# A change to a kernel

A Trainium2 kernel in raw Bass. Each change is traced through the code before it is run; then its result is given, and at the end why.

## The inputs

From the reference program:

~~~python
D_MODEL = 1024
BATCH = 1
SEQ = 512
DEPTH = 2
CTX_LEN = 256
GRID_W = 64
N_MIXERS = 2
N_HEADS = 8
HEAD_DIM = 64
V_DIM = 2 * HEAD_DIM
QK_WIDTH = N_HEADS * 2 * HEAD_DIM
V_WIDTH = N_HEADS * V_DIM
ROPE_THETA = 10000.0
ROPE_PAIRS = HEAD_DIM // 4
N_FOURIER_GROUPS = 4
FOURIER_GROUP = D_MODEL // N_FOURIER_GROUPS
D_FF = 2816
N_MOD = 9
Q_BLOCK = 128
EPS = 1e-6
N_ATTN_LAYERS = (DEPTH + N_MIXERS - 1) // N_MIXERS
N_FOURIER_LAYERS = DEPTH // N_MIXERS
DEPTH_2 = 1
NSA_HEADS = 8
NSA_KV_HEADS = 2
NSA_GROUP = NSA_HEADS // NSA_KV_HEADS
SWA_HEADS = 8
SWA_KV_HEADS = 2
SWA_GROUP = SWA_HEADS // SWA_KV_HEADS
NSA_WIDTH = NSA_HEADS * HEAD_DIM
SWA_WIDTH = SWA_HEADS * HEAD_DIM
NSA_KV_WIDTH = NSA_KV_HEADS * HEAD_DIM
SWA_KV_WIDTH = SWA_KV_HEADS * HEAD_DIM
CMP_LEN = 32
CMP_STRIDE = 16
CMP_HIDDEN = 256
SLC_LEN = 64
SLC_TOPK = 8
NSA_WINDOW = 256
SLC_QUERY_CHUNK = 64
SWA_WINDOW = 128
BAND_BLOCK = 128
N_GROUPS = 4
EXPERTS_PER_GROUP = 8
EXPERT_TOPK = 2
EXPERT_FF = 256
def setup_inputs(seed=0):
    out = dict(first_inputs(seed))
    for name, value in second_inputs(seed + 1).items():
        if name != "x":
            out[name + "_2"] = value
    return out
def setup_inputs(seed=0):
    import zlib
    import numpy as np
    out = dict(_drawn_inputs(seed))
    spreads = {}
    factors = {'attn_q_g': 4.855,
     'attn_k_g': 4.042,
     'attn_lam_q1': 3.201,
     'attn_lam_k1': 3.914,
     'attn_lam_q2': 3.43,
     'attn_lam_k2': 5.482,
     'norm_mix_g_2': 4.053,
     'cmp_pos_k_2': 6.729,
     'b_group_2': 27.456,
     'b_expert_2': 20.81,
     'norm_final_g_2': 8.048,
     'cmp_pos_v_2': 5.382,
     'sinks_2': 8.0,
     'norm_ffn_g_2': 5.878}
    for name, (base, spread) in spreads.items():
        noise = np.random.default_rng([zlib.crc32(name.encode()), seed]).standard_normal(out[name].shape)
        drawn = base * np.exp(spread * noise) if base else spread * noise
        out[name] = jnp.asarray(drawn.astype(out[name].dtype))
    for name, factor in factors.items():
        out[name] = (out[name] * factor).astype(out[name].dtype)
    return out
~~~

## The kernel

This version passes the check below. Parts that the changes do not touch are left out, as marked.

~~~python
from contextlib import ExitStack
import numpy as np
import concourse.bass as bass
from concourse import mybir
F32 = mybir.dt.float32
F32R = mybir.dt.float32r
ALU = mybir.AluOpType
ACT = mybir.ActivationFunctionType
AX_X = mybir.AxisListType.X
ds = bass.ds
P = 128
D = 1024
KD = D // P
NX = 512
NY = 256
NT = NX + NY
FF = 2816
KF = FF // P
NMOD = 9
# ... lines 20 to 30 left out
HEADS = 8
HD = 64
KT = NT // P
LAMBDA_INIT = 0.2
SLOTS = 3
SLOT = 2 * KD * P
# ... lines 37 to 39 left out
        self.sem = ctx.enter_context(nc.semaphore(name))
        self.at = 0
class Ring:
    def __init__(self, ctx, nc):
        self.buf = ctx.enter_context(nc.sbuf_tensor("weights", [P, SLOTS, SLOT], F32))
        self.landed = [ctx.enter_context(nc.semaphore(f"slab_landed{s}")) for s in range(SLOTS)]
        self.used = [ctx.enter_context(nc.semaphore(f"slab_used{s}")) for s in range(SLOTS)]
# ... lines 47 to 64 left out
def build(nc, io, ctx):
    def sb(name, shape, at=ctx, dtype=F32):
        return at.enter_context(nc.sbuf_tensor(name, shape, dtype))
    def count(name):
        return Count(ctx, nc, name)
    ring = Ring(ctx, nc)
    ring_at = nc.sbuf_base - SLOTS * SLOT * 4
    ps = ctx.enter_context(nc.psum_tensor("ps", [P, 8, 512], F32))
# ... lines 73 to 75 left out
    eps = sb("eps", [P, 1])
    mods = [sb(f"mods{i}", [P, NMOD * KD, 2 - i]) for i in range(2)]
    mod_gain = [sb(f"mod_gain{i}", [P, 3, KD, 2 - i]) for i in range(2)]
    bmod = sb("bmod", [P, NMOD * KD, 2])
    normg = sb("normg", [P, 3 * KD, 2])
# ... lines 81 to 84 left out
    ident = sb("ident", [P, P])
# ... lines 86 to 104 left out
    warm = sb("warm", [P, 1])
# ... lines 106 to 109 left out
    def placed(name, at, shape, dtype=F32):
# ... lines 111 to 119 left out
    def load_expert(sync, j, gate_up=True, down=True):
# ... lines 121 to 128 left out
    def stage_buffers(tag, which=("big", "work"), own=None):
# ... lines 130 to 140 left out
        cond_row = work[:, 6 * D:8 * D].rearrange("p (c k) -> p c k", c=2)
        return own
    loaded = count("inputs_loaded")
    tables = count("tables_landed")
# ... lines 145 to 150 left out
    const_set = count("constants_set")
    silu_done = count("condition_silu")
    mod_landed = [count(f"mod_weights_landed{b}") for b in range(2)]
    mod_summed = count("mod_sums")
    mod_used = [count(f"mod_stored{b}") for b in range(2)]
    small_landed = count("mod_tables_landed")
# ... lines 157 to 169 left out
    in_low = count("input_low_part")
# ... lines 171 to 199 left out
    nm = {n: count("norm_" + n) for n in ("squared", "summed", "sums", "rooted", "spread", "early_high",
                                          "early_low")}
    def clear_squares(vector, cols):
        vector.memset(square_sum[:, 0:cols], 0.0).then_inc(nm["summed"].sem, 1)
    def square_tile(scalar, i, x, cols):
        scalar.wait_ge(nm["summed"].sem, i + (nm["summed"].at + 1))
        scalar.activation(last_square[:, 0:cols], x, ACT.Square).then_inc(nm["squared"].sem, 1)
    def add_square(vector, i, cols):
        vector.wait_ge(nm["squared"].sem, i + (nm["squared"].at + 1))
        vector.wait_ge(nm["summed"].sem, i + (nm["summed"].at + 1))
        vector.tensor_tensor(square_sum[:, 0:cols], square_sum[:, 0:cols], last_square[:, 0:cols], ALU.add)\
            .then_inc(nm["summed"].sem, 1)
# ... lines 212 to 222 stand in the diff
        mm.then_inc(nm["sums"].sem, 1)
    def spread_roots(pe, cols):
        pe.wait_ge(nm["rooted"].sem, nm["rooted"].at + 2)
        for j in range(cols // P):
            mm = pe.matmul(ps[:, 6 + j // 4, j % 4 * P:(j % 4 + 1) * P], inverse[:, 1, j:j + 1].to_broadcast([P, P]), ident[:],
                           start=True, stop=True)
            if j in (3, cols // P - 1):
                mm.then_inc(nm["spread"].sem, 1)
    def token_roots(scalar, cols):
        scalar.wait_ge(nm["sums"].sem, nm["sums"].at + 1)
        scalar.activation(inverse[:, 0, 0:cols // P], token_sums[:, 0:cols // P], ACT.Sqrt, bias=eps[:, 0:1], scale=1.0 / D)\
            .then_inc(nm["rooted"].sem, 1)
    def invert_roots(vector, cols):
        vector.wait_ge(nm["rooted"].sem, nm["rooted"].at + 1)
        vector.reciprocal(inverse[:, 1, 0:cols // P], inverse[:, 0, 0:cols // P]).then_inc(nm["rooted"].sem, 1)
    def spread_row(c):
        return ps[:, 6, :] if c == 0 else ps[:, 7, 0:NY]
    def normed(streams):
        for name, n in (("sums", 1), ("rooted", 2), ("spread", streams)):
            nm[name].at += n
# ... lines 243 to 251 left out
    def early_low(gpsimd, w_high, w_low):
# ... lines 253 to 256 left out
                                     quarter(w_high[:, s, :], c).bitcast(F32), ALU.subtract).then_inc(nm["early_low"].sem, 1)
            gpsimd.wait_ge(nm["early_low"].sem, nm["early_low"].at + 4 * s + 4)
# ... lines 259 to 281 left out
    def sum_mod(vector, i, b, tile, n, landed, sums):
        conds = 2 - i
        vector.wait_ge(mod_landed[b].sem, landed)
        for j in range(n):
            for c in range(conds):
                last = c == conds - 1
# ... lines 288 to 292 left out
        vector.wait_ge(mod_summed.sem, sums)
        at = ds(tile, n)
        vector.tensor_tensor(mods[i][:, at, :], mod_sum[:, b, 0:n, 0:conds], bmod[:, at, 0:conds], ALU.add)\
            .then_inc(mod_used[b].sem, 1)
    def gains_of_mods(vector, i, norms, gates):
        for b in range(2):
            vector.wait_ge(mod_used[b].sem, mod_used[b].at)
        for j in norms:
            a = (3 * j + 1) * KD
            step(vector.scalar_tensor_tensor(mod_gain[i][:, j], mods[i][:, a:a + KD, :], 1.0,
                                             normg[:, j * KD:(j + 1) * KD, 0:2 - i], ALU.add, ALU.mult))
        halve(vector, i, gates)
    def halve(vector, i, gates):
        for j in gates:
            g = mods[i][:, j * KD:(j + 1) * KD, :]
            step(vector.tensor_scalar(g, g, 0.5, None, ALU.mult))
        steps_done(vector)
# ... lines 310 to 316 stand in the diff
        w = [sb(f"first_mod{c}", [P, KD, n], own) for c, n in enumerate(parts)]
        line = [sb(f"first_mod_line{c}", [P, n], own) for c, n in enumerate(parts)]
        sm = {n: count("start_" + n) for n in ("x", "product", "line", "turned", "mods")}
        xs = xy[:]
        with nc.Block() as block:
            @block.sync
# ... lines 323 to 363 stand in the diff
                vector.memset(eps[:], EPS).then_inc(const_set.sem, 1)
                open_counts(vector, hidden_low + act_done + added + mod_used + [mod_summed])
# ... lines 366 to 389 stand in the diff
                scalar.wait_ge(loaded.sem, 16)
                scalar.activation(cond[:], cond[:], ACT.Silu).then_inc(silu_done.sem, 1)
                scalar.wait_ge(sm["x"].sem, 16)
# ... lines 393 to 406 stand in the diff
        @block.sync
        def _(sync):
            for dst, src, landed in loads:
                sync.dma_start(dst, src).then_inc(landed.sem, 16)
# ... lines 411 to 429 left out
        def _(vector):
            invert_roots(vector, NX)
            vector.wait_ge(nm["spread"].sem, nm["spread"].at + 1)
            for k in range(KD):
                vector.scalar_tensor_tensor(h[:, k, 0:NX], xy[:, k, 0:NX], gain[:, k, 0:1], spread_row(0), ALU.mult, ALU.mult)\
                    .then_inc(scaled.sem, 1)
            vector.wait_ge(scaled.sem, c0 + KD)
        normed(1)
# ... lines 438 to 453 stand in the diff
                    item(ph, t, 0)
                    split(ph, t + 1, 0)
                    item(ph, t, 1)
            split(ph, turns - 1, 1)
            item(ph, turns - 1, 0)
            if j + 1 < len(phases):
# ... lines 460 to 466 stand in the diff
        h_high, h_low = (sb(f"h_{p}{tag}", [P, KD, cols], own, F32R) for p in ("high", "low"))
        scratch = sb("scratch" + tag, [P, 7 * D], own)
        full = scratch[:, 0:KD * cols].rearrange("p (k n) -> p k n", k=KD)
        streams = STREAMS[:2 if cols > NX else 1]
        ns = len(streams)
        cuts = FF_PARTS[2 - ns]
        a_high, a_low = (sb(f"hidden_{p}{tag}", [P, cuts[0], cols], own, F32R) for p in ("high", "low"))
        w_high, w_low = (sb(f"weights_{p}{tag}", [P, 2, SLOT], own, F32R) for p in ("high", "low"))
        dturns = KD // 2
        phases = []
        n = first = 0
        for c, tiles in enumerate(cuts):
            phases.append(("gate_up", tiles // 2, n, first // 2, tiles, io[name + "_gu"], first, (0, SLOT)))
# ... lines 480 to 484 left out
        n0 = list(ring.n)
        names = (high_done, slab_done, silu_g, act_done, hidden_high, hidden_low, added)
        b0, c0, s0, a0, e0, o0, r0 = ([c.at for c in cs] for cs in names)
        if mod is not None:
            conds, per = 2 - mod, sum(MOD_TURN[mod])
            at = [0, MOD_TURN[mod][0] * D, per * D, (per + conds) * D]
            mod_w = [scratch[:, at[b]:at[b + 1]].rearrange("p (a k) -> p a k", k=D) for b in range(2)]
            cond_row = scratch[:, at[2]:at[3]].rearrange("p (c k) -> p c k", k=D)
            first_tile = 0 if mod else MOD_BEFORE[0]
            w0 = [c.at for c in mod_used]
            l0 = [c.at for c in mod_landed]
            m0 = mod_summed.at
            t0, k0 = small_landed.at, silu_done.at
# ... lines 498 to 504 stand in the diff
            load_mod(sync, mod, b, u * per + (first_tile + 3 * b), MOD_TURN[mod][b])
        def sum_mod_turn(vector, b, u):
            n, before = MOD_TURN[mod][b], 3 * b
            sum_mod(vector, mod, b, u * per + (first_tile + before), n, u * 16 + (l0[b] + 16),
                    u * (per * conds) + (m0 + (before + n) * conds))
        def gate_up(s, j, c):
            return ps[:, 3 * s + j, :] if c == 0 else ps[:, 3 * s + 2, j * NY:(j + 1) * NY]
        def down(s, c):
            return ps[:, 3 * s + 2, :] if ns == 1 else ps[:, 3 * s + c, 0:streams[c][1]]
# ... lines 514 to 536 stand in the diff
                    if j + 1 < len(phases):
                        w, slab0, (left, right) = phases[j + 1][5:8]
                        prefetch(sync, [(s, w[i, slab0 + s, :, left:right]) for s in range(2)],
                                 [n + n1 + turns for n in n0])
                prefetch(sync, nxt, [n + slabs_of_slot for n in n0])
            @block.tensor
            def _(pe):
# ... lines 544 to 553 left out
                def slab(ph, t, s, first):
                    kind, turns, n1, turn0, tiles = ph[:5]
                    def input_ready(k):
                        if k % 2 == 0:
                            pe.wait_ge(nm["early_low"].sem, l1 + k // 2 + 1)
# ... lines 559 to 589 left out
                    else:
                        pe.wait_ge(added[s].sem, t * ns + (r0[s] + turn0 * ns))
                        for c, (a, n) in enumerate(streams):
                            mm = three(down(s, c), lambda w, f: w[:, s, f * P:(f + 1) * P],
# ... lines 594 to 601 stand in the diff
                        if ns > 1 and kind == "gate_up" and n1 > 0:
                            pe.wait_ge(added[s].sem, r0[s] + (n1 - turn0) * ns)
                        elif ns > 1 and kind == "down":
                            pe.wait_ge(act_done[s].sem, a0[s] + (n1 - turn0) * ns)
# ... lines 606 to 611 left out
            def _(scalar):
                def split(ph, t, s):
                    n = ph[7][1] - ph[7][0]
                    scalar.wait_ge(ring.landed[s], t * 16 + 16 * (n0[s] + ph[2] + 1))
                    scalar.wait_ge(slab_done[s].sem, t + (c0[s] + ph[2]))
                    scalar.activation(w_high[:, s, 0:n], ring.buf[:, s, 0:n], ACT.Copy).then_inc(high_done[s].sem, 1)
                def item(ph, t, s):
                    kind, turn0 = ph[0], ph[3]
                    if kind == "gate_up":
                        scalar.wait_ge(slab_done[s].sem, t + (c0[s] + ph[2] + 1))
                        scalar.wait_ge(hidden_low[s].sem, t + (o0[s] + turn0))
                        for c, (a, n) in enumerate(streams):
                            scalar.activation(tmp[:, s, a:a + n], gate_up(s, 0, c), ACT.Silu).then_inc(silu_g[s].sem, 1)
                        scalar.wait_ge(act_done[s].sem, t * ns + (a0[s] + (turn0 + 1) * ns))
                        scalar.sem_inc(room_act.sem, 1)
# ... lines 627 to 633 stand in the diff
                def before(j):
                    if j == 0 and mod is not None:
                        scalar.wait_ge(small_landed.sem, t0 + 48)
# ... lines 637 to 643 stand in the diff
                    for k in range(KD):
                        scalar.wait_ge(scaled.sem, z0 + c * KD + k + 1)
                        scalar.activation(h_high[:, k, a:a + n], full[:, k, a:a + n], ACT.Identity,
                                          bias=shift[:, k, c:c + 1]).then_inc(in_high.sem, 1)
# ... lines 648 to 654 left out
            def _(vector):
                def split(ph, t, s):
                    n = ph[7][1] - ph[7][0]
                    vector.wait_ge(high_done[s].sem, t + (b0[s] + ph[2] + 1))
                    vector.tensor_tensor(w_low[:, s, 0:n], ring.buf[:, s, 0:n], w_high[:, s, 0:n].bitcast(F32),
                                         ALU.subtract).then_inc(ring.used[s], 1)
                def item(ph, t, s):
                    kind, turn0 = ph[0], ph[3]
                    if kind == "gate_up":
                        for c, (a, n) in enumerate(streams):
                            vector.wait_ge(silu_g[s].sem, t * ns + (s0[s] + turn0 * ns + c + 1))
                            vector.tensor_tensor(tmp[:, s, a:a + n], gate_up(s, 1, c), tmp[:, s, a:a + n], ALU.mult)\
                                .then_inc(act_done[s].sem, 1)
                        vector.wait_ge(hidden_high[s].sem, t + (e0[s] + turn0 + 1))
                        at = ds(t * 2 + s, 1)
# ... lines 670 to 676 stand in the diff
                        for c, (a, n) in enumerate(streams):
                            x = xy[:, ds(t * 2 + s, 1), a:a + n].rearrange("p a n -> p (a n)")
# ... lines 679 to 685 stand in the diff
                        vector.wait_ge(silu_done.sem, k0 + 1)
                    if j == 1 and mod == 0:
                        for s in range(2):
                            vector.wait_ge(mod_used[s].sem, w0[s] + phases[0][1])
                        halve(vector, 0, (2,))
                    if j == 2 and mod == 1:
                        for s in range(2):
# ... lines 693 to 705 stand in the diff
                        if k < KD:
                            vector.scalar_tensor_tensor(full[:, k, a:a + n], xy[:, k, a:a + n], gain[:, k, c:c + 1],
                                                        spread_row(c), ALU.mult, ALU.mult).then_inc(scaled.sem, 1)
                        if k > 0:
                            done = c * KD + k
                            vector.wait_ge(scaled.sem, z0 + done)
                            vector.wait_ge(in_high.sem, h0 + done)
                            vector.scalar_tensor_tensor(h_low[:, k - 1, a:a + n], full[:, k - 1, a:a + n],
# ... lines 714 to 723 stand in the diff
            small_landed.at += 48
            silu_done.at += 1
        for c in norm_names:
# ... lines 727 to 735 left out
    def store_output(block, dst, first):
        @block.sync
        def _(sync):
            for k in range(KD):
                sync.wait_ge(scaled.sem, first + k + 1)
# ... lines 741 to 747 left out
    def first_mixer(nxt):
        gain, shift, gate = mod_gain[0][:, 1], chunk(0, 3), chunk(0, 5)
# ... lines 750 to 755 left out
        Q = placed("Q", 32 * K1, [P, HEADS, NX])
        K = placed("K", 48 * K1, [P, HEADS, NT])
# ... lines 758 to 766 left out
        split = {}
        for name, at in homes.items():
# ... lines 769 to 784 left out
        n0 = list(ring.n)
# ... lines 786 to 791 left out
        def spread(pe, bank, n, hd, rows):
# ... lines 793 to 800 left out
            eng.wait_ge(fm["w_high"].sem, i + 1)
# ... lines 802 to 808 left out
        with nc.Block() as block:
# ... lines 810 to 823 left out
            def _(pe):
# ... lines 825 to 835 left out
                def square_sums(i):
                    pe.wait_ge(fm["evacuated"].sem, i + 1)
                    hd = i % HEADS
                    first, last = hd == 0, hd == HEADS - 1
# ... lines 840 to 845 left out
                def turn_head(i):
# ... lines 847 to 850 left out
                    T, rows = (Q, rows_q) if which == 0 else (K, rows_k)
# ... lines 852 to 858 left out
                    pe.wait_ge(fm["in_low"].sem, k + 1)
# ... lines 860 to 862 left out
                            mm.then_inc(fm["product"].sem, 1)
# ... lines 864 to 872 left out
                    mm.then_inc(fm["product"].sem, 1)
# ... lines 874 to 881 left out
                        pe.wait_ge(fm["in_low"].sem, 2 * KD)
# ... lines 883 to 885 left out
                    mm.then_inc(fm["product"].sem, 1)
# ... lines 887 to 912 left out
            def _(scalar):
                def w_high(i):
                    s = i // 2 % 2
                    scalar.wait_ge(ring.landed[s], 16 * (n0[s] + i // 4 + 1))
                    if last_use(i) is not None:
                        scalar.wait_ge(fm["product"].sem, last_use(i) + 1)
                    scalar.activation(split[home_of[i]][0], ring.buf[:, s, i % 2 * T1:(i % 2 + 1) * T1], ACT.Copy)\
                        .then_inc(fm["w_high"].sem, 1)
                def evacuate(i):
                    scalar.wait_ge(fm["product"].sem, i + 1)
# ... lines 923 to 933 left out
                def v_split(v):
                    scalar.wait_ge(ring.landed[v % 2], 16 * (n0[v % 2] + 4 + v // 2 + 1))
                    if v < 2:
                        scalar.wait_ge(fm["product"].sem, 15 + v)
                    else:
                        scalar.wait_ge(fm["v_product"].sem, KT * (v - 1))
                    scalar.activation(v_high[v % 2], ring.buf[:, v % 2, :].rearrange("p (k n) -> p k n", k=KD), ACT.Copy)\
# ... lines 941 to 947 stand in the diff
                    scalar.wait_ge(fm["scaled"].sem, c * KD + k + 1)
                    scalar.activation(h_high[:, k, a:a + n], full[:, k, a:a + n], ACT.Identity,
# ... lines 950 to 955 stand in the diff
                for k in range(KD):
                    in_high(k, 1)
                w_high(6)
# ... lines 959 to 994 left out
            def _(gpsimd):
                for i in range(3):
                    w_low(gpsimd, i)
                for i in range(2 * HEADS):
                    hd, which = i % HEADS, i // HEADS
                    T = (Q, K)[which]
# ... lines 1001 to 1004 left out
            def _(vector):
# ... lines 1006 to 1019 left out
                def in_low(k, c):
# ... lines 1021 to 1025 left out
                        .then_inc(fm["in_low"].sem, 1)
                def stream(c, between):
                    a, n = STREAMS[c]
                    vector.wait_ge(nm["spread"].sem, nm["spread"].at + c + 1)
# ... lines 1030 to 1036 left out
                def finish_head(i):
                    hd, which = i % HEADS, i // HEADS
                    T = (Q, K)[which]
# ... lines 1040 to 1101 left out
        tiles = HEADS * QT
        sc = ps[:, 0:4, :].rearrange("p (c b) n -> p c (b n)", c=2)
        tp = ps[:, 4:6, :].rearrange("p b n -> p (b n)")
        n1 = list(ring.n)
# ... lines 1106 to 1126 left out
                def turn(u):
                    pe.wait_ge(fm["differences"].sem, u + 1)
                    if u > 0:
                        pe.wait_ge(fm["turned_copied"].sem, u)
                    for m in range(KT):
                        mm = pe.transpose(tp[:, m * P:(m + 1) * P], pr[u % 2][:, 0, m * P:(m + 1) * P], ident[:])
                    mm.then_inc(fm["turned"].sem, 1)
# ... lines 1134 to 1199 left out
                    scalar.wait_ge(fm["turned"].sem, u + 1)
# ... lines 1201 to 1216 left out
                        scalar.wait_ge(fm["turned"].sem, u - 1)
# ... lines 1218 to 1316 left out
    def project_residual(block, w, src, gate, nxt, ready, experts_ahead=False):
        turns = 2
        n0 = list(ring.n)
# ... lines 1320 to 1396 left out
        t0, p0, w0 = tables.at, [c.at for c in proj_done], [c.at for c in raw_done]
# ... lines 1398 to 1437 left out
        phases = [("queries", 2, 0, F[:, 0:8], HD ** -0.5, ACT.Copy), ("keys", 2, 2, F[:, 8:16], 1.0, ACT.Copy),
                  ("gates", 4, 4, G, 1.0, ACT.Sigmoid)]
        turns = 8
        h_high, h_low = split_h
        w_high, w_low = split_w
        w = io["w_in"]
        n0 = list(ring.n)
        norm_names = (scaled, in_high, in_low)
        z0, h0, j0 = (c.at for c in norm_names)
        l1 = nm["early_low"].at
# ... lines 1448 to 1478 left out
                                pe.wait_ge(nm["early_low"].sem, l1 + k // 2 + 1)
# ... lines 1480 to 1493 left out
                def split(ph, t, s):
                    scalar.wait_ge(ring.landed[s], t * 16 + 16 * (n0[s] + ph[2] + 1))
                    scalar.wait_ge(proj_done[s].sem, t * 2 + (p0[s] + 2 * ph[2]))
                    scalar.activation(w_high[:, s, :], ring.buf[:, s, :], ACT.Copy).then_inc(high_done[s].sem, 1)
# ... lines 1498 to 1519 left out
                def split(ph, t, s):
                    vector.wait_ge(high_done[s].sem, t + (b0[s] + ph[2] + 1))
                    vector.tensor_tensor(w_low[:, s, :], ring.buf[:, s, :], w_high[:, s, :].bitcast(F32),
                                         ALU.subtract).then_inc(ring.used[s], 1)
                invert_roots(vector, NX)
                vector.wait_ge(nm["spread"].sem, nm["spread"].at + 1)
# ... lines 1526 to 1554 left out
        t0, p0, w0, u0, v0 = tables.at, proj_done[0].at, raw_done[0].at, turn_done[0].at, turn_ev[0].at
# ... lines 1556 to 1613 left out
        t0, k0, p0, w0, u0, v0 = (c.at for c in (tables, t1_done[0], proj_done[0], raw_done[0], turn_done[0], turn_ev[0]))
# ... lines 1615 to 1691 left out
        near, first, window = (hbuf[:, KD * NX:], 0, 1152) if t % 2 == 0 else (odd, 0, 1152)
# ... lines 1693 to 1761 left out
            def turn(c):
                u, blks = chunks[c]
                q = u % TT
                if c >= 2:
                    copied_chunk(pe, c - 2)
                for br, a in blks:
                    if br == 0:
                        pe.wait_ge(bm["by_vec"].sem, 2 * (u + 1))
                    else:
                        pe.wait_ge(bm["by_pool"].sem, 6 * u + {3: 2, 1: 4, 2: 6}[br])
                n = 0
                for br, a in blks:
                    for b in range(2):
                        w = min(P, width(br, q))
                        mm = pe.transpose(ps[0:w, 6 + c % 2, n * P:(n + 1) * P], probs(q, b, br)[:, a * P:a * P + w], ident[:])
                        n += 1
                mm.then_inc(bm["turned"].sem, 1)
# ... lines 1779 to 1865 left out
                    vector.wait_ge(bm["turned"].sem, c + 1)
# ... lines 1867 to 1903 left out
                    scalar.wait_ge(bm["turned"].sem, c + 1)
# ... lines 1905 to 1911 left out
        turns = 2
        w = io["w_ab"]
        n0 = list(ring.n)
# ... lines 1915 to 1971 left out
    def route():
        TT = NX // P
        NE, NG, PER = EXPERTS, GROUPS, EXPERTS // GROUPS
# ... lines 1975 to 1977 left out
        wr, rb, rev, base, slot_no, before, slot_table = (dst for dst, _, _ in router_tables())
# ... lines 1979 to 1984 left out
        shift = part(NE)
# ... lines 1986 to 2171 left out
    def experts():
# ... lines 2173 to 2176 left out
        gate = [work[:, 3 * D + b * 2 * P:3 * D + (b + 1) * 2 * P] for b in range(2)]
# ... lines 2178 to 2190 left out
        with nc.Block() as block:
# ... lines 2192 to 2241 left out
                def turn(n):
                    pe.wait_ge(x_landed[n % 2].sem, 16 * (n // 2 + 1))
                    if n > 0:
                        for c in (rows_by_act, rows_by_vec):
                            pe.wait_ge(c.sem, n)
                    for k in range(KD):
                        mm = pe.transpose(rows_ps[:, k * P:(k + 1) * P], xin(n)[:, k * P:(k + 1) * P], ident[:])
                    mm.then_inc(rows_turned.sem, 1)
# ... lines 2250 to 2286 left out
            def _(scalar):
                def turn(n):
                    scalar.wait_ge(rows_turned.sem, n + 1)
                    if n > 0:
                        scalar.wait_ge(hidden_mm.sem, n)
                    scalar.activation(gT[:, 0:KD // 2, :].rearrange("p k n -> p (k n)"), rows_ps[:, 0:HF], ACT.Copy)\
                        .then_inc(rows_by_act.sem, 1)
                def gate_up(n):
# ... lines 2295 to 2307 left out
            def _(vector):
                def turn(n):
                    vector.wait_ge(rows_turned.sem, n + 1)
                    if n > 0:
                        vector.wait_ge(hidden_mm.sem, n)
                    vector.tensor_copy(gT[:, KD // 2:KD, :].rearrange("p k n -> p (k n)"), rows_ps[:, HF:D])\
                        .then_inc(rows_by_vec.sem, 1)
                def gate_up(n):
# ... lines 2316 to 2331 left out
    def combine():
# ... lines 2333 to 2337 left out
        def turned(i):
            return ps[:, 2 * (i % 2):2 + 2 * (i % 2), :].rearrange("p b n -> p (b n)")
        with nc.Block() as block:
# ... lines 2341 to 2351 left out
                    pe.wait_ge(nm["squared"].sem, q0 + i + 1)
# ... lines 2353 to 2374 left out
                        .then_inc(nm["squared"].sem, 1)
            @block.vector
            def _(vector):
# ... lines 2378 to 2383 left out
                def add(i):
                    vector.wait_ge(turn_done[0].sem, u0 + i + 1)
                    cols = xy[:, :, i * P:(i + 1) * P]
# ... lines 2387 to 2396 left out
        added[0].at += TT
    def two(w, a=0):
        return [(s, w[a + s]) for s in range(2)]
# ... lines 2400 to 2406 stand in the diff
    own = stage_buffers("_1")
    with nc.Block() as block:
        norm(block, mod_gain[1][:, 1], chunk(1, 3),
             [(dst, io[name], tables) for dst, name in zip(dft_tables(), ("dft_feature", "dft_token"))])
    F = work[:, 0:KD * NX].rearrange("p (k n) -> p k n", k=KD)
# ... lines 2412 to 2418 left out
    F = big[:, 0:16 * NX].rearrange("p (k n) -> p k n", k=16)
    G = big[:, 16 * NX:32 * NX].rearrange("p (k n) -> p k n", k=16)
    V2 = rope[:].rearrange("p a n -> p (a n)")[:, 0:12 * P].rearrange("p (t n) -> p t n", t=4)
    split = ExitStack()
# ... lines 2423 to 2440 left out
    first = scaled.at
# ... lines 2442 to 2452 left out
def layouts(a):
# ... lines 2454 to 2476 left out
    af, at = 2 * np.pi * (np.outer(f, f) % W) / W, 2 * np.pi * (np.outer(t, t) % NX) / NX
# ... lines 2478 to 2527 left out
    cols = np.concatenate([a["x"][0], a["ctx"][0]]).T
    L["xy"] = cols.reshape(KD, P, NT).transpose(1, 0, 2)
    L["cond_columns"] = np.zeros((P, KD, 32), np.float32)
# ... lines 2531 to 2537 stand in the diff
    L["w_mod"] = a["w_mod"].transpose(0, 2, 1).reshape(2, NMOD * KD, P, D)
    b = a["b_mod"].reshape(2, NMOD * KD, P).transpose(0, 2, 1)
    L["b_mod"] = np.repeat(b[..., None], 2, axis=3)
# ... lines 2541 to 2551 left out
    arrays, io = {}, {}
    for name, a in layouts({k: np.asarray(v) for k, v in inputs.items()}).items():
        arrays[f"in_{name}"] = np.ascontiguousarray(a)
        io[name] = nc.dram_tensor(f"in_{name}", a.shape, F32, kind="ExternalInput").ap()
    for name, rows in (("token_rows", NX), ("pair_rows", 2 * NX)):
        io[name] = nc.dram_tensor(name, (rows, D), F32, kind="Internal").ap()
# ... lines 2558 to 2561 left out
~~~

## The check

Each version is built for the chip and then run in the instruction-level simulator with its race detector on. The run must end, and the outputs must be finite and agree with the reference within bounds. A version can fail by a data race, a semaphore race, a deadlock, NaN or inf, wrong values, a read of memory that it has not written, or a refusal by the build. The simulator fills memory that was never written with NaN and refuses most reads of bytes that still belong to an earlier tile.

## Change 1, to the kernel above

~~~diff
--- before.py
+++ after.py
@@ -212,11 +212,11 @@
     def squares_taken():
         nm["squared"].at += KD
         nm["summed"].at += KD
-    def sum_squares(pe, cols):
-        pe.wait_ge(nm["summed"].sem, nm["summed"].at)
+    def sum_squares(pe, cols, ahead=0):
+        pe.wait_ge(nm["summed"].sem, nm["summed"].at + ahead)
         for j in range(cols // P):
             pe.matmul(token_sums[:, j:j + 1], square_sum[:, j * P:(j + 1) * P], ones[:, 0:1], start=(j == 0), stop=False)
-        pe.wait_ge(nm["squared"].sem, nm["squared"].at)
+        pe.wait_ge(nm["squared"].sem, nm["squared"].at + ahead)
         for j in range(cols // P):
             mm = pe.matmul(token_sums[:, j:j + 1], last_square[:, j * P:(j + 1) * P], ones[:, 0:1], start=False,
                            stop=(j == cols // P - 1))
@@ -310,7 +310,7 @@
     MOD_TURN = ((3, 2), (3, 3))
     MOD_BEFORE = [NMOD * KD - KF // 2 * sum(n) for n in MOD_TURN]
     def start(nxt):
-        parts = [4 * P] * (MOD_BEFORE[0] // 4) + [MOD_BEFORE[0] % 4 * P]
+        parts = [MOD_BEFORE[0] % 4 * P] + [4 * P] * (MOD_BEFORE[0] // 4)
         own = ExitStack()
         cond = sb("cond_columns", [P, KD, 32], own)
         chosen = sb("condition_rows", [P, 2], own)
@@ -323,41 +323,51 @@
             def _(sync):
                 sync.dma_start(cond[:], io["cond_columns"]).then_inc(loaded.sem, 16)
                 sync.dma_start(xs, io["xy"]).then_inc(sm["x"].sem, 16)
-                sync.dma_start(w[0][:], io["w_mod_first"][0, :, :, 0:parts[0]]).then_inc(tables.sem, 16)
-                for dst, name in ((chosen[:], "condition_rows"), (ident[:], "ident")):
-                    sync.dma_start(dst, io[name]).then_inc(small_landed.sem, 16)
-                sync.dma_start(bmod[:], io["b_mod"][0]).then_inc(small_landed.sem, 16)
-                sync.dma_start(normg[:], io["norm_g"][0]).then_inc(small_landed.sem, 16)
                 for c, n in enumerate(parts):
-                    if c > 0:
-                        sync.wait_ge(tables.sem, 16 * c)
-                        sync.dma_start(w[c][:], io["w_mod_first"][c, :, :, 0:n]).then_inc(tables.sem, 16)
+                    if c >= 2:
+                        sync.wait_ge(mod_landed[c % 2].sem, 16 * (c // 2))
+                    sync.dma_start(w[c][:], io["w_mod_first"][c, :, :, 0:n]).then_inc(mod_landed[c % 2].sem, 16)
+                    if c == 0:
+                        for dst, name in ((chosen[:], "condition_rows"), (ident[:], "ident")):
+                            sync.dma_start(dst, io[name]).then_inc(tables.sem, 16)
+                        sync.dma_start(bmod[:], io["b_mod"][0]).then_inc(small_landed.sem, 16)
+                        sync.dma_start(normg[:], io["norm_g"][0]).then_inc(small_landed.sem, 16)
                     if c >= 3:
                         prefetch(sync, nxt[c - 3:c - 2], ring.n)
-                sync.wait_ge(small_landed.sem, 64)
+                sync.wait_ge(small_landed.sem, 32)
+                sync.wait_ge(tables.sem, 32)
             @block.tensor
             def _(pe):
                 open_counts(pe, turn_done + proj_done + slab_done)
                 pe.wait_ge(silu_done.sem, 1)
-                pe.wait_ge(small_landed.sem, 64)
-                def turn(c):
-                    pe.wait_ge(sm["line"].sem, c + 1)
-                    if c >= 2:
-                        pe.wait_ge(sm["mods"].sem, 3 * (c - 1))
-                    for i in range(parts[c] // P):
-                        mm = pe.matmul(ps[:, 5 + c % 2, 2 * i:2 * i + 2], line[c][:, i * P:(i + 1) * P], chosen[:],
-                                       start=True, stop=True)
-                    mm.then_inc(sm["turned"].sem, 1)
-                for c, n in enumerate(parts):
-                    pe.wait_ge(tables.sem, 16 * (c + 1))
+                def product(c):
+                    n = parts[c]
+                    pe.wait_ge(mod_landed[c % 2].sem, 16 * (c // 2 + 1))
                     for half in range(2):
                         for j in range(4):
                             mm = pe.matmul(ps[32 * j:32 * j + 32, c, 0:n], cond[:, 2 * j + half, :], w[c][:, 2 * j + half, :],
                                            start=(half == 0), stop=(half == 1))
                     mm.then_inc(sm["product"].sem, 1)
-                    if c > 0:
-                        turn(c - 1)
-                turn(len(parts) - 1)
+                def turn(c):
+                    pe.wait_ge(sm["line"].sem, c + 1)
+                    for i in range(parts[c] // P):
+                        mm = pe.matmul(ps[:, c, 2 * i:2 * i + 2], line[c][:, i * P:(i + 1) * P], chosen[:],
+                                       start=True, stop=True)
+                    mm.then_inc(sm["turned"].sem, 1)
+                product(0)
+                product(1)
+                pe.wait_ge(tables.sem, 32)
+                turn(0)
+                turn(1)
+                pe.wait_ge(const_set.sem, 2)
+                sum_squares(pe, NT, KD)
+                product(2)
+                spread_roots(pe, NT)
+                turn(2)
+                product(3)
+                turn(3)
+                product(4)
+                turn(4)
             @block.vector
             def _(vector):
                 vector.memset(ones[:], 1.0).then_inc(const_set.sem, 1)
@@ -366,24 +376,24 @@
                 clear_squares(vector, NT)
                 for k in range(KD - 1):
                     add_square(vector, k, NT)
-                vector.wait_ge(small_landed.sem, 64)
-                for c in range(len(parts)):
+                vector.wait_ge(small_landed.sem, 32)
+                vector.wait_ge(sm["turned"].sem, 1)
+                last = MOD_BEFORE[0] - 1
+                vector.tensor_tensor(mods[0][:, last, :], ps[:, 0, 0:2], bmod[:, last, :], ALU.add).then_inc(sm["mods"].sem, 1)
+                for c in range(1, len(parts)):
+                    if c == 2:
+                        invert_roots(vector, NT)
                     vector.wait_ge(sm["turned"].sem, c + 1)
-                    if c == len(parts) - 1:
-                        a = MOD_BEFORE[0] - 1
-                        vector.tensor_tensor(mods[0][:, a, :], ps[:, 5 + c % 2, 0:2], bmod[:, a, :], ALU.add)\
-                            .then_inc(sm["mods"].sem, 1)
-                        continue
-                    both = ps[:, 5 + c % 2, 0:8].rearrange("p (k a c) -> p k a c", k=2, a=2)
+                    both = ps[:, c, 0:8].rearrange("p (k a c) -> p k a c", k=2, a=2)
+                    k = 2 * c - 2
                     for a in range(2):
-                        at = slice(a * KD + 2 * c, a * KD + 2 * c + 2)
+                        at = slice(a * KD + k, a * KD + k + 2)
                         vector.tensor_tensor(mods[0][:, at, :], both[:, :, a, :], bmod[:, at, :], ALU.add)\
                             .then_inc(sm["mods"].sem, 1)
-                    vector.wait_ge(sm["mods"].sem, 3 * c + 2)
-                    vector.scalar_tensor_tensor(mod_gain[0][:, 0, 2 * c:2 * c + 2, :],
-                                                mods[0][:, KD + 2 * c:KD + 2 * c + 2, :], 1.0,
-                                                normg[:, 2 * c:2 * c + 2, :], ALU.add, ALU.mult).then_inc(sm["mods"].sem, 1)
-                vector.wait_ge(sm["mods"].sem, 3 * (len(parts) - 1) + 1)
+                    vector.wait_ge(sm["mods"].sem, 3 * c)
+                    vector.scalar_tensor_tensor(mod_gain[0][:, 0, k:k + 2, :], mods[0][:, KD + k:KD + k + 2, :], 1.0,
+                                                normg[:, k:k + 2, :], ALU.add, ALU.mult).then_inc(sm["mods"].sem, 1)
+                vector.wait_ge(sm["mods"].sem, 3 * len(parts) - 2)
             @block.scalar
             def _(scalar):
                 open_counts(scalar, raw_done + exp_done + turn_ev)
@@ -393,14 +403,18 @@
                 for k in range(KD):
                     square_tile(scalar, k, xs[:, k, :], NT)
                 for c in range(len(parts)):
+                    if c == 2:
+                        token_roots(scalar, NT)
                     scalar.wait_ge(sm["product"].sem, c + 1)
                     scalar.activation(line[c][:], ps[:, c, 0:parts[c]], ACT.Copy).then_inc(sm["line"].sem, 1)
-                scalar.activation(warm[:, 0:1], eps[:], ACT.Sqrt)
         squares_taken()
-        tables.at = 16 * len(parts)
+        normed(2)
+        tables.at = 32
+        for c in range(len(parts)):
+            mod_landed[c % 2].at += 16
         silu_done.at = 1
         loaded.at = 16
-        small_landed.at = 64
+        small_landed.at = 32
         own.close()
     def norm(block, gain, shift, loads=(), experts_ahead=False, summed=False):
         c0, f0 = scaled.at, shifted.at
@@ -438,16 +452,21 @@
         scaled.at += KD
         if shift is not None:
             shifted.at += KD
-    def split_ahead(eng, phases, split, item, before=None, early=False):
+    def split_ahead(eng, phases, split, item, before=None, early=False, pause=None):
         for j, ph in enumerate(phases):
             turns = ph[1]
             if before is not None:
                 before(j)
-            first = 1 if early and j == 0 else 0
-            if first:
+            first = 0
+            if early and j == 0 or pause is not None and j == len(phases) - 1:
+                first = 1
+                if j > 0:
+                    split(ph, 0, 1)
                 item(ph, 0, 0)
                 split(ph, 1, 0)
                 item(ph, 0, 1)
+                if j > 0:
+                    pause()
             if first < turns - 1:
                 with eng.Fori(first, turns - 1) as t:
                     split(ph, t, 1)
@@ -460,7 +479,7 @@
                 split(phases[j + 1], 0, 0)
             item(ph, turns - 1, 1)
     STREAMS = ((0, NX), (NX, NY))
-    def feed_forward(name, i, cols, gain, shift, gate, nxt, mod=None):
+    def feed_forward(name, i, cols, gain, shift, gate, nxt, mod=None, rooted=False):
         nonlocal mod_w, cond_row
         tag = f"_{name}_{i}"
         own = ExitStack()
@@ -498,7 +517,7 @@
             mod_turns = KF // 2 + mod
         norm_names = (scaled, in_high, in_low)
         z0, h0, j0 = (c.at for c in norm_names)
-        x0, l1 = nm["spread"].at, nm["early_low"].at
+        x0, l1 = nm["spread"].at - (ns if rooted else 0), nm["early_low"].at
         def mod_turn(ph):
             return ph[3] + (mod if ph[2] > 0 else 0)
         def load_mod_turn(sync, b, u):
@@ -514,23 +533,38 @@
         with nc.Block() as block:
             @block.sync
             def _(sync):
-                if mod is not None:
-                    sync.wait_ge(in_low.sem, j0 + KD * ns)
-                    sync.dma_start(cond_row, io["cond"][:, 0:conds, :]).then_inc(small_landed.sem, 16)
-                    sync.dma_start(bmod[:], io["b_mod"][mod]).then_inc(small_landed.sem, 16)
-                    sync.dma_start(normg[:], io["norm_g"][mod]).then_inc(small_landed.sem, 16)
+                def load_slab(ph, t, s):
+                    kind, turns, n1, turn0, tiles, w, slab0, (left, right) = ph
+                    sync.wait_ge(ring.used[s], t + (n0[s] + n1 + 1))
+                    slab = w[i, ds(t * 2 + (slab0 + 2 + s), 1), :, left:right].rearrange("a p n -> (a p) n")
+                    sync.dma_start(ring.buf[:, s, 0:right - left], slab).then_inc(ring.landed[s], 16)
                 for j, ph in enumerate(phases):
-                    kind, turns, n1, turn0, tiles, w, slab0, (left, right) = ph
-                    if mod is not None and (kind == "gate_up" or (mod and j == 1)):
+                    kind, turns, n1, turn0 = ph[:4]
+                    first = 0
+                    if j == 0:
+                        first = 1
+                        load_slab(ph, 0, 0)
+                        if mod is not None:
+                            sync.wait_ge(in_low.sem, j0 + KD * ns)
+                            sync.dma_start(cond_row, io["cond"][:, 0:conds, :]).then_inc(small_landed.sem, 16)
+                            sync.dma_start(bmod[:], io["b_mod"][mod]).then_inc(small_landed.sem, 16)
+                            sync.dma_start(normg[:], io["norm_g"][mod]).then_inc(small_landed.sem, 16)
+                            for b in range(2):
+                                sync.wait_ge(mod_used[b].sem, w0[b])
+                                load_mod_turn(sync, b, 0)
+                        load_slab(ph, 0, 1)
+                        if mod is not None:
+                            for b in range(2):
+                                sync.wait_ge(mod_used[b].sem, w0[b] + 1)
+                                load_mod_turn(sync, b, 1)
+                    elif mod is not None and (kind == "gate_up" or (mod and j == 1)):
                         u = mod_turn(ph) if kind == "gate_up" else phases[0][1]
                         for b in range(2):
                             sync.wait_ge(mod_used[b].sem, w0[b] + u)
                             load_mod_turn(sync, b, u)
-                    with sync.Fori(0, turns - 1) as t:
+                    with sync.Fori(first, turns - 1) as t:
                         for s in range(2):
-                            sync.wait_ge(ring.used[s], t + (n0[s] + n1 + 1))
-                            slab = w[i, ds(t * 2 + (slab0 + 2 + s), 1), :, left:right].rearrange("a p n -> (a p) n")
-                            sync.dma_start(ring.buf[:, s, 0:right - left], slab).then_inc(ring.landed[s], 16)
+                            load_slab(ph, t, s)
                             if mod is not None and kind == "gate_up":
                                 sync.wait_ge(mod_used[s].sem, t + (w0[s] + mod_turn(ph) + 1))
                                 load_mod_turn(sync, s, t + (mod_turn(ph) + 1))
@@ -594,8 +628,9 @@
                                        lambda f: (a_high[:, f, a:a + n], a_low[:, f, a:a + n]), tiles,
                                        hidden_ready if first and c == 0 else None)
                     mm.then_inc(slab_done[s].sem, 1)
-                sum_squares(pe, cols)
-                spread_roots(pe, cols)
+                if not rooted:
+                    sum_squares(pe, cols)
+                    spread_roots(pe, cols)
                 for ph in phases:
                     kind, turns, n1, turn0 = ph[:4]
                     for s in range(2):
@@ -627,7 +662,7 @@
                         scalar.activation(a_high[:, ds(t * 2 + s, 1), :].rearrange("p a n -> p (a n)"),
                                           tmp[:, s, 0:cols], ACT.Copy).then_inc(hidden_high[s].sem, 1)
                     elif ph is phases[-1]:
-                        if isinstance(t, int) and s == 1:
+                        if isinstance(t, int) and t == dturns - 1 and s == 1:
                             scalar.activation(warm[:, 0:1], eps[:], ACT.Sqrt)
                         scalar.wait_ge(added[s].sem, t * ns + (r0[s] + (turn0 + 1) * ns))
                         square_tile(scalar, t * 2 + s, xy[:, ds(t * 2 + s, 1), 0:cols].rearrange("p a n -> p (a n)"), cols)
@@ -637,7 +672,8 @@
                         scalar.activation(cond_row, cond_row, ACT.Silu).then_inc(silu_done.sem, 1)
                 for c in range(2):
                     early_high(scalar, w_high, 0, c, n0)
-                token_roots(scalar, cols)
+                if not rooted:
+                    token_roots(scalar, cols)
                 for c in range(2, 4):
                     early_high(scalar, w_high, 0, c, n0)
                 for c, (a, n) in enumerate(streams):
@@ -670,7 +706,7 @@
                         vector.tensor_tensor(a_low[:, at, :].rearrange("p a n -> p (a n)"), tmp[:, s, 0:cols],
                                              a_high[:, at, :].rearrange("p a n -> p (a n)").bitcast(F32), ALU.subtract)\
                             .then_inc(hidden_low[s].sem, 1)
-                        if mod is not None:
+                        if mod is not None and not (mod == 0 and s == 1 and ph is phases[-2] and isinstance(t, int) and t == ph[1] - 1):
                             sum_mod_turn(vector, s, t + mod_turn(ph))
                     else:
                         vector.wait_ge(slab_done[s].sem, t + (c0[s] + ph[2] + 1))
@@ -679,7 +715,7 @@
                             g = gate[:, ds(t * 2 + s, 1), c:c + 1].rearrange("p a n -> p (a n)")
                             vector.scalar_tensor_tensor(x, down(s, c), g, x, ALU.mult, ALU.add)\
                                 .then_inc(added[s].sem, 1)
-                        if ph is phases[-1] and not (isinstance(t, int) and s == 1):
+                        if ph is phases[-1] and not (isinstance(t, int) and t == dturns - 1 and s == 1):
                             add_square(vector, t * 2 + s, cols)
                 def before(j):
                     if j == 0 and mod is not None:
@@ -693,13 +729,16 @@
                             sum_mod_turn(vector, s, phases[0][1])
                     if j == len(phases) - 1:
                         clear_squares(vector, cols)
-                        if mod is not None:
-                            for s in range(2):
-                                mod_landed[s].at += 16 * mod_turns
-                                mod_used[s].at += mod_turns
-                            mod_summed.at += mod_turns * per * conds
-                            gains_of_mods(vector, mod, *(((1, 2), (8,)) if mod == 0 else ((0, 1, 2), (2, 8))))
-                invert_roots(vector, cols)
+                def last_mods():
+                    if mod == 0:
+                        sum_mod_turn(vector, 1, mod_turns - 1)
+                    for s in range(2):
+                        mod_landed[s].at += 16 * mod_turns
+                        mod_used[s].at += mod_turns
+                    mod_summed.at += mod_turns * per * conds
+                    gains_of_mods(vector, mod, *(((1, 2), (8,)) if mod == 0 else ((0, 1, 2), (2, 8))))
+                if not rooted:
+                    invert_roots(vector, cols)
                 for c, (a, n) in enumerate(streams):
                     vector.wait_ge(nm["spread"].sem, x0 + c + 1)
                     for k in range(KD + 1):
@@ -714,10 +753,11 @@
                                                         shift[:, k - 1, c:c + 1], h_high[:, k - 1, a:a + n].bitcast(F32),
                                                         ALU.add, ALU.subtract).then_inc(in_low.sem, 1)
                 vector.wait_ge(in_low.sem, j0 + KD * ns)
-                split_ahead(vector, phases, split, item, before, True)
+                split_ahead(vector, phases, split, item, before, True, None if mod is None else last_mods)
                 for s in range(2):
                     vector.wait_ge(added[s].sem, r0[s] + len(cuts) * dturns * ns)
-        normed(ns)
+        if not rooted:
+            normed(ns)
         split_early()
         squares_taken()
         if mod is not None:
@@ -941,7 +981,7 @@
                         .then_inc(fm["v_high"].sem, 1)
                 w_high(0)
                 token_roots(scalar, NT)
-                for i in range(1, 6):
+                for i in range(1, 3):
                     w_high(i)
                 def in_high(k, c):
                     a, n = STREAMS[c]
@@ -950,6 +990,8 @@
                                       bias=shift[:, k, c:c + 1]).then_inc(fm["in_high"].sem, 1)
                 for k in range(KD):
                     in_high(k, 0)
+                    if k in (0, 2, 4):
+                        w_high(3 + k // 2)
                 scalar.wait_ge(fm["tables_ready"].sem, 1)
                 evacuate(0)
                 evacuate(1)
@@ -2400,7 +2442,7 @@
     def chunk(i, j):
         return mods[i][:, j * KD:(j + 1) * KD, :]
     start(first_gu("ffn1", 0))
-    feed_forward("ffn1", 0, NT, mod_gain[0][:, 0], chunk(0, 0), chunk(0, 2), two(io["w_qk"]), mod=0)
+    feed_forward("ffn1", 0, NT, mod_gain[0][:, 0], chunk(0, 0), chunk(0, 2), two(io["w_qk"]), mod=0, rooted=True)
     first_mixer(first_gu("ffn2", 0))
     feed_forward("ffn2", 0, NX, mod_gain[0][:, 2], chunk(0, 6), chunk(0, 8), first_gu("ffn1", 1), mod=1)
     feed_forward("ffn1", 1, NX, mod_gain[1][:, 0], chunk(1, 0), chunk(1, 2), two(io["w_f"]))
@@ -2531,7 +2573,7 @@
     for j, v in enumerate((a["c"][0], a["c_ctx"])):
         L["cond_columns"][:, :, j] = v.reshape(KD, P).T
     L["condition_rows"] = np.stack([np.arange(P) % 32 == j for j in range(2)], axis=1).astype(np.float32)
-    first = np.arange(2 * KD).reshape(2, KD).T.reshape(-1).tolist() + [2 * KD] * 4
+    first = [2 * KD] * 4 + np.arange(2 * KD).reshape(2, KD).T.reshape(-1).tolist()
     w = a["w_mod"][0].reshape(KD, P, NMOD * KD, P)[:, :, first, :]
     L["w_mod_first"] = w.reshape(KD, P, 5, 4 * P).transpose(2, 1, 0, 3)
     L["cond"] = np.broadcast_to(np.stack([a["c"][0], a["c_ctx"]]), (P, 2, D))
~~~

### Trace

1. Hunks in order.
 - `sum_squares` gains `ahead`.
 - `parts` puts the short part first.
 - `start`: sync moves weights to `mod_landed`, and `chosen`/`ident` to `tables`. PE puts products and turns in banks 0 to 4 and runs the sums and the spread (banks 6, 7). Vector gains `invert_roots`, scalar gains `token_roots`, and the closing counts change.
 - `split_ahead` gains `pause`. `feed_forward` gains `rooted`, peels turn 0 of its loads, defers one mod sum and moves the gains into `last_mods`.
 - `first_mixer`'s scalar delays `w_high(3..5)`.
 - The `ffn1` call and the `first` layout follow.

2. Shapes. `MOD_BEFORE[0]` is 9·8 − 11·5 = 17, so `parts` is [128, 512, 512, 512, 512]. The layout list is `[2 * KD] * 4` and then 0, 8, 1, 9, …: 20 tiles, which fits the reshape to (5, 4P). Part 0 columns 0:128 are tile 16, and `last` is 16. Part 1 holds 0, 8, 1, 9; vector reads `(k a c)` with `k = 2 * c - 2` = 0, so `at` is 0:2 and 8:10. Part 4 gives k = 6, hence 6:8 and 14:16. The two sides agree.

3. Can two weight loads fill one semaphore? c=0 and c=1 use different ones. c=2 is issued after `mod_landed[0]` ≥ 16, c=3 after `mod_landed[1]` ≥ 16, c=4 after `mod_landed[0]` ≥ 32. PE waits 16, 16, 32, 32, 48. At most one is in flight per semaphore, as the Trainium skill's DMA page asks. `tables` and `small_landed` each take two transfers, and every waiter waits for the whole 32. The ending counts, 48 and 32 for `mod_landed`, match `l0`.

4. Norm counts in `start`, where `summed.at` and `squared.at` are still 0. `clear_squares` makes `summed` 1 and seven `add_square`s make it 8; scalar makes eight squares. `sum_squares(pe, NT, KD)` waits 8 and 8, and the eighth square stays in `last_square`, which the second matmul set adds. `const_set` reaches 2 from `ones` and `eps`, and PE waits for that; scalar's `eps` read follows PE's `sums`. `token_roots` makes `rooted` 1, `invert_roots` 2, and `spread_roots` waits 2. `ident` is covered by `tables` ≥ 32.

5. Does `start` deadlock? PE: products 0 and 1, turns 0 and 1, sums, product 2, spread, turn 2. Scalar: all squares, line 0, line 1, `token_roots`, line 2. Vector: adds, turned 1, turned 2, `invert_roots`, turned 3. Turns 0 and 1 need lines 0 and 1, which need only products 0 and 1. The sums need only squares and adds, which precede the lines and roots on their engines. Spread needs vector past c=1, which needs turned 2. Every wait points backwards. `mods`: 1, then 4, 7, 10, 13; the inner wait `3 * c` is 3 at c=1 and 12 at c=4, and the last wait is 13.

6. PSUM in `start`. `turn(c)` writes bank c after `line` c+1, so scalar has finished reading `product(c)`. Vector reads the bank after `turned`, and nothing writes bank c again. The turn matmuls each start and stop, so clearing the bank's bits loses no partial sum. Could `token_sums` lie in banks 0 to 4? There a vector read of `ps[:, 1, 0:8]` could meet the sums. Its definition is in left-out lines, so this stays open. Banks 6 and 7 are written only by the spread, `token_sums` aside.

7. Does the spread survive into `ffn1`? `gate_up` and `down` use banks 0 to 5. `normed(2)` sets `spread.at` to 2, so `x0 = 2 - 2 = 0` and vector waits 1 and 2, already met. All five root steps are guarded by `rooted`, and the final `normed` is too.

8. Sync in `feed_forward`. `load_slab(ph, 0, 0)` now stands before the `in_low` wait, and the condition row comes after it. It needs `ring.used[0]` from the early split of slot 0, whose `early_high` calls precede scalar's stream and `before(0)`. No visible loop arises. It writes `ring.buf`, not `scratch`; the `scratch` loads still follow `in_low` ≥ `j0 + KD * ns`, when `full` is dead. Next come mod turn 0 for both b, slab (0,1), and mod turn 1 after `mod_used` ≥ `w0 + 1`. Vector reaches that through item(0,0), split(1,0), item(0,1): split(1,0) needs slab (0,0), loaded, and both items need early weights and mod turn 0, loaded. The loop resumes at t=1 with slab (1,0), needing `used[0]` from split(1,0). With `mod` None only the slabs run. `mod=1` at j=1 still reaches the `elif`.

9. `split_ahead` with `pause`. In the last phase vector does split(0,1), item(0,0), split(1,0), item(0,1), `last_mods`, then the loop from 1. That is the order of a rolled t=0 trip, so scalar's different unrolling matches. t is now an int 0 there; the added `t == dturns - 1` keeps `add_square` for tile 1, which scalar's `square_tile(2)` awaits. Without that term the counts would disagree; it is present in both places.

10. The deferred sum. For `mod == 0`, turn 10, b=1 is skipped in the last gate/up item and done as `sum_mod_turn(vector, 1, 10)`. It is the last in the cumulative `mod_summed` order, and nothing sums in between. Sync's largest `mod_used` wait is `w0 + 10`, for loading turn 10. `before(1)` waits `w0 + phases[0][1]`; with two or more cuts `phases[-2]` is not phase 0, so that wait is met. `FF_PARTS` is left out, but hidden high and low for 22 tiles of 768 fp32 would be 22·768·4·2 = 135168 bytes per partition on top of `scratch` and the weights, so one cut is implausible. `mod_w[1]`, `bmod` and `mod_sum` are not rewritten before the pause. `mod_used.at` is raised before `gains_of_mods` reads it. The gains written serve later stages; this stage's `gate` was halved at j=1.

11. `first_mixer` scalar. `w_high` still runs in numeric order, so its counts hold. `w_high(3)` now follows `in_high(0, 0)`, which needs `scaled` 1 from vector; 4 follows `in_high(2, 0)` and 5 follows `in_high(4, 0)`. Could vector demand one of these first? Pool takes `w_low` 0 to 2; the low halves of 3 to 5 stand in left-out vector lines, perhaps in `between` of `stream`. If those sit before the matching scale, the engines block each other. The printed lines show no such wait. Slot reuse for `w_high(4)` needs low halves 0 and 1, which Pool makes from `w_high` 0 and 1, still early.

12. Weighing. No printed wait is unmet and no count is off. The riskiest new access is vector's read of banks 6 and 7 one block after the spread, closed by `x0 = nm["spread"].at - (ns if rooted else 0)` and by `gate_up`/`down` staying below bank 6. What remains is the unseen order of the low halves in `first_mixer` (a deadlock) and the unseen bank of `token_sums` (a conflict), the first weighing more. The version is expected to pass.

Verdict before the run: it passes the check (chance of passing: 82 in 100).

### Result

The version passed the check. It also gave the right result on a Trainium2 chip.

## Why change 1 passed

A near version deadlocked:

~~~text
DeadlockException: Deadlock detected!
simulate(): machine quiescent with 5 timeline(s) still parked — deadlock:
  Core 0: DVE waits for ACT, ACT waits for DVE.
  The program has branches, so an instruction said to be still to come may never run.
  Core 0: DVE is stuck at I-4285 (EventSemaphore, just before kernel.py:210): norm_squared (Sem226) is 10 and must be >= 11. ACT I-3319 (Activation, kernel.py:206) adds 1 on each pass of its loop, and ACT is stuck in that loop at I-19140; 43 more instructions would add to it.
[cut]
~~~

From that version to this one:

~~~diff
--- before.py
+++ after.py
@@ -663,5 +663,5 @@
                                           tmp[:, s, 0:cols], ACT.Copy).then_inc(hidden_high[s].sem, 1)
                     elif ph is phases[-1]:
-                        if isinstance(t, int) and s == 1:
+                        if isinstance(t, int) and t == dturns - 1 and s == 1:
                             scalar.activation(warm[:, 0:1], eps[:], ACT.Sqrt)
                         scalar.wait_ge(added[s].sem, t * ns + (r0[s] + (turn0 + 1) * ns))
@@ -716,5 +716,5 @@
                             vector.scalar_tensor_tensor(x, down(s, c), g, x, ALU.mult, ALU.add)\
                                 .then_inc(added[s].sem, 1)
-                        if ph is phases[-1] and not (isinstance(t, int) and s == 1):
+                        if ph is phases[-1] and not (isinstance(t, int) and t == dturns - 1 and s == 1):
                             add_square(vector, t * 2 + s, cols)
                 def before(j):
~~~

The place most likely to break is the vector queue's count of squares in the last phase. `pause` peels turn 0 there, so `item(ph, 0, 1)` runs with the Python integer 0. The guard `not (isinstance(t, int) and t == dturns - 1 and s == 1)` leaves out only tile 7 (`dturns` is 4), so tile 1 still gets its `add_square`.

Without the added term, tile 1 is skipped. On entering the first `feed_forward`, `nm["summed"].at` and `nm["squared"].at` are both 8. The clear raises `summed` to 9 and tile 0 raises it to 10. Scalar squares tiles 0 and 1, so `squared` reaches 10. Its `square_tile` for tile 2 then needs `summed` at 2 + 9 = 11, which never comes.

Vector's `add_square` for tile 2 waits for `squared` at 2 + 9 = 11. The message shows that half: `norm_squared` "is 10 and must be >= 11", DVE waiting for ACT and ACT for DVE. The printed excerpt does not give ACT's wait; the count in the code does.

The deciding rule comes from the code: an integer `t` no longer means the last turn, so the guard must name that turn. The version also gave the right result on the chip.

The trace in hindsight. Step 9 decided it: it named the term that keeps tile 1's `add_square` and the `square_tile(2)` that awaits it. Its words on scalar's unrolling rested on a left-out call.

Step 5: "which need only products 0 and 1" is false. On scalar the lines also stand behind all eight `square_tile` calls, which wait on vector's clear and adds. "The sums need only squares and adds" also leaves out the `const_set` wait and turns 0 and 1, which stand ahead of the sums on PE. No cycle follows.

Step 6's "Banks 6 and 7 are written only by the spread" rested on left-out lines, since it leaves `token_sums` unplaced. The runs found no conflict there.

Step 7's "five root steps" are four in the diff: `sum_squares`, `spread_roots`, `token_roots` and `invert_roots`. All four are guarded, so its conclusion holds.

Step 10's single-cut doubt closes on printed sizes: 135168 bytes with 49152 for `h_high` and `h_low`, 28672 for `scratch`, 32768 for split weights and 24576 for the ring make 270336, above 224 KiB.

Step 11's doubt about left-out vector lines is settled by the pass.

To carry over. When a change peels another turn out of a rolled loop, check every `isinstance(t, int)` guard that stood for "last turn", and recount the increments it drops against the other engine's next wait.
